# A change to a kernel

A Trainium2 kernel in Tile. Each change is traced through the code before it is run; then its result is given, and at the end why.

## The inputs

From the reference program:

~~~python
D_MODEL = 1024
BATCH = 1
SEQ = 1024
DEPTH = 1
DEC_BATCH = 1
DEC_SEQ = 32
PAST_LEN = 1024
CHUNK = 64
D_ATT = D_MODEL // 2
D_SSM = D_MODEL // 2
D_MIX = D_ATT + D_SSM
N_HEADS = D_ATT // 64
HEAD_DIM = 64
SSM_GROUP = 16
N_SSM_GROUPS = D_SSM // SSM_GROUP
STATE_DIM = 64
Q_BLOCK = 128
EPS = 1e-6
D_IN = 4 * D_ATT + 2 * D_SSM
kernel_name = 'hymba_s5_stickbreaking_stream_step'
~~~

The reference program's inputs, by name, type and shape:

~~~text
x_prompt: float32 [1, 1024, 1024]
x_sample: float32 [1, 32, 1024]
cache_k: float32 [1, 1, 1024, 8, 64]
cache_v: float32 [1, 1, 1024, 8, 64]
state_ssm_re: float32 [1, 1, 32, 64]
state_ssm_im: float32 [1, 1, 32, 64]
ln_g: float32 [1, 1024]
w_in: float32 [1, 1024, 3072]
ssm_a_re: float32 [1, 32, 64]
ssm_a_im: float32 [1, 32, 64]
ssm_log_dt: float32 [1, 32]
ssm_b_re: float32 [1, 32, 64, 16]
ssm_b_im: float32 [1, 32, 64, 16]
ssm_c_re: float32 [1, 32, 16, 64]
ssm_c_im: float32 [1, 32, 16, 64]
ssm_d: float32 [1, 512]
w_glu: float32 [1, 512, 512]
b_glu: float32 [1, 512]
g_att: float32 [1, 512]
g_ssm: float32 [1, 512]
w_out: float32 [1, 1024, 1024]
final_g: float32 [1024]
~~~

## The kernel

This version passes the check below. Parts that the changes do not touch are left out, as marked.

~~~python
import math
from contextlib import ExitStack
import concourse.bass as bass
import concourse.tile as tile
from concourse import mybir
from concourse._compat import with_exitstack
F32 = mybir.dt.float32
F32R = mybir.dt.float32r
BF = mybir.dt.bfloat16
I32 = mybir.dt.int32
AF = mybir.ActivationFunctionType
OP = mybir.AluOpType
D = 1024
TP = 1024
TS = 32
T = TP + TS
H = 8
KT = D // 128
EPS = 1e-6
TC = [(0, 256), (256, 384), (640, 416)]
# ... lines 21 to 26 stand in the diff
CW = 1057
RATIO = (0.55, 1.1, 1.1, 1.1, 1.1, 1.1, 1.1, 0.7)
VIRT = 1500.0
@with_exitstack
def hymba_step(ctx, tc, xT, xn, w_in, ln_g, kcT, vc, w_glu, b_glu, w_out, g_att, g_ssm, final_g,
               prm, h0, bmat, cvec, cbd, dsk, consts_in,
               y_out, kT_out, vT_out, st_out):
    nc = tc.nc
    const = ctx.enter_context(tc.tile_pool(name="const", bufs=1))
    big = ctx.enter_context(tc.tile_pool(name="big", bufs=1))
    wst = ctx.enter_context(tc.tile_pool(name="wst", bufs=2))
    dram = ctx.enter_context(tc.tile_pool(name="dram", bufs=1, space=bass.MemoryType.DRAM))
    psum = ctx.enter_context(tc.tile_pool(name="psum", bufs=1, space=bass.MemoryType.PSUM))
    ctx.enter_context(tc.manual_schedule())
    def pt(tag, n):
        return psum.tile([128, 512], F32, name=tag, tag=tag, bufs=n)
    def p_pj():
        return pt("pj", 2)
# ... lines 45 to 48 left out
    def p_pv():
        return pt("pv", 1)
    def act(out, in_, f=AF.Copy, **kw):
        nc.scalar.activation(out, in_, f, **kw)
    def tt(out, a, b, op, eng=None):
        (eng or nc.vector).tensor_tensor(out, a, b, op)
    def ts(out, a, s1, s2, o1, o2=None, eng=None):
        if o2 is None:
            (eng or nc.vector).tensor_scalar(out, a, s1, None, o1)
        else:
            (eng or nc.vector).tensor_scalar(out, a, s1, s2, o1, o2)
    lng = const.tile([128, KT], F32, name="lng")
    nc.sync.dma_start(lng, ln_g)
    xh = big.tile([128, KT, T], F32R, name="xh")
    xl = big.tile([128, KT, T], F32R, name="xl")
    raw_t, hi_t, lo_t = {}, {}, {}
    NWC = 24
    def w_load(ci):
        r = wst.tile([128, KT // 2, 128], F32, name="w_raw", bufs=1)
        nc.scalar.dma_start(r, w_in[ci // 2][:, KT // 2 * (ci % 2):KT // 2 * (ci % 2 + 1)])
        raw_t[ci] = r
    def w_split(ci, eng=None):
        if ci % 2 == 0:
            hi_t[ci // 2] = wst.tile([128, KT, 128], F32R, name="w_hi")
            lo_t[ci // 2] = wst.tile([128, KT, 128], F32R, name="w_lo")
        c = slice(KT // 2 * (ci % 2), KT // 2 * (ci % 2 + 1))
        h, l = hi_t[ci // 2][:, c], lo_t[ci // 2][:, c]
        act(h, raw_t[ci])
        tt(l, raw_t.pop(ci), h, OP.subtract, eng or nc.gpsimd)
    U0, GS0, Q0 = 0, 4, 8
# ... lines 79 to 85 left out
    mhalf = const.tile([128, 1], F32, name="mhalf")
    nc.vector.memset(mhalf, -0.5)
    gatt = const.tile([128, 4], F32, name="gatt")
    gssm = const.tile([128, 4], F32, name="gssm")
    bglu = const.tile([128, 4], F32, name="bglu")
    rsA = const.tile([128, 9], F32, name="rsA")
    rsS = const.tile([128, 9], F32, name="rsS")
    Q = {}
    def open_pair0():
        p0 = ctx.enter_context(tc.tile_pool(name="p0", bufs=1))
# ... lines 96 to 107 left out
        Q["sqA"] = p0.tile([128, T], F32, name="sqA")
    qB, kB, kL, vS = {}, {}, {}, {}
    kvst = ctx.enter_context(tc.tile_pool(name="kvst", bufs=2))
# ... lines 111 to 122 stand in the diff
        a_ = const.tile([128, 9], F32, name="sums1")
        b_ = const.tile([128, 9], F32, name="sums2")
        nc.vector.memset(s_, 1.0)
        for b in range(9):
            n = min(128, T - 128 * b)
            nc.tensor.matmul(pp[:n, b:b + 1], sq[:, 128 * b:128 * b + n], ones,
                             start=True, stop=True)
        nc.vector.tensor_copy(s_[:, 0:8], pp[:, 0:8])
        nc.vector.tensor_copy(s_[0:TS, 8:9], pp[0:TS, 8:9])
        rsqrt(rs, s_, 1.0 / 512, a_, b_)
    s2 = ExitStack()
    ss = s2.enter_context(tc.tile_pool(name="ss", bufs=1))
    pin = ss.tile([128, 3, 16], F32, name="pin")
    nc.sync.dma_start(pin, prm)
    xTr = xT.rearrange("(k p) t -> p k t", p=128)
    rsx = const.tile([128, T], F32, name="rsx")
    xin = tc.tile_pool(name="xin", bufs=1, side="right")
    xp = xin.__enter__()
    xr = {}
    def x_load(i):
        t0, n = TC[i]
        xr[i] = xp.tile([128, KT, n], F32, name=f"xr{i}")
        for k in range(0, KT, 4):
            nc.sync.dma_start(xr[i][:, k:k + 4], xTr[:, k:k + 4, t0:t0 + n])
    def x_split(i, k):
        t0, n = TC[i]
        c = xh[:, k, t0:t0 + n]
        act(c, xr[i][:, k], scale=lng[:, k:k + 1])
        nc.vector.scalar_tensor_tensor(xl[:, k, t0:t0 + n], xr[i][:, k], lng[:, k:k + 1], c,
# ... lines 152 to 168 stand in the diff
            nc.tensor.matmul(ps[:m, b:b + 1], sq[:, 0, 128 * b:128 * b + m], ones, start=True, stop=True)
            if m < 128:
                nc.vector.tensor_copy(rst[:m, 1, b0 + b:b0 + b + 1], ps[:m, b:b + 1])
                nb_ = b
            else:
                nb_ = b + 1
# ... lines 175 to 187 stand in the diff
        t0, n = TC[0]
        if h == 0:
            xr[0] = xp.tile([128, KT, n], F32, name="xr0")
        nc.scalar.dma_start(xr[0][:, c], xTr[:, c, t0:t0 + n])
# ... lines 192 to 194 left out
    nc.sync.dma_start(ident, consts_in[:, 0:128])
    cst = xp.tile([128, 160], F32, name="cst")
    nc.sync.dma_start(cst, consts_in[:, 128:288])
    nc.sync.dma_start(gatt, g_att)
    nc.sync.dma_start(gssm, g_ssm)
    nc.sync.dma_start(bglu, b_glu)
    nc.vector.memset(rst[:, 1], 1.0)
    for h in range(2):
        raw_t[h] = w0[:, 4 * h:4 * h + 4]
    for h in range(2):
        w_split(h, nc.vector)
        for k in range(4 * h, 4 * h + 4):
# ... lines 207 to 214 stand in the diff
            f[0] -= 1
        while later and later[0][0] <= 0:
            later.pop(0)[1]()
    def proj(ci, evac, bank=p_pj):
        wh, wl = hi_t.pop(ci), lo_t.pop(ci)
        for i, (t0, n) in enumerate(TC):
            ps = bank()
            for k in range(KT):
                for a, b, f in ((wh, xh, 0), (wh, xl, 1), (wl, xh, 2)):
                    nc.tensor.matmul(ps[:, :n], a[:, k], b[:, k, t0:t0 + n],
                                     start=(k == 0 and f == 0), stop=(k == KT - 1 and f == 2))
                if i < 2 and k == 4 and ci + 1 < NWC:
                    w_split(2 * ci + 2 + i)
                if k == 1 and i and 2 * ci + 2 + i < 2 * NWC:
                    w_load(2 * ci + 2 + i)
                yield 3 * (n + 6) / 2.4
                run_later()
            evac(i, t0, n, ps)
        yield 0.0
# ... lines 234 to 237 left out
    def flush():
        while later:
            run_later()
    def split_q(p, st):
        def evac(i, t0, n, ps):
            m = min(n, TP - t0)
            c = slice(t0, t0 + m)
# ... lines 245 to 248 left out
            tt(qa[64:128, c], qo[0:64, :m], qa[0:64, c], OP.subtract)
            tt(qb[0:64, c], qo[64:128, :m], qb[64:128, c], OP.subtract)
            if m < n:
                for hh in range(2):
                    r = slice(64 * hh, 64 * hh + 64)
                    s = 32 * (2 * (p % 2) + hh)
                    act(Q["BDh"][r, p, s:s + 32], qo[r, m:n])
                    tt(Q["BDl"][r, p, s:s + 32], qo[r, m:n], Q["BDh"][r, p, s:s + 32], OP.subtract)
        return evac
    def split_k(p, st):
        def evac(i, t0, n, ps):
            m = min(n, TP - t0)
            c = slice(t0, t0 + m)
            ko = scaled(i, t0, n, ps, st)
            nc.sync.dma_start(kT_out[p * 128:(p + 1) * 128, t0:t0 + n], ko[:, :n])
            ka, kb, kl = Q["K"], kB[p % 2], kL[p % 2]
# ... lines 265 to 274 left out
    def split_v(p, st):
        def evac(i, t0, n, ps):
            vo = scaled(i, t0, n, ps, st)
            nc.sync.dma_start(vT_out[p * 128:(p + 1) * 128, t0:t0 + n], vo[:, :n])
            def fin():
# ... lines 280 to 290 left out
            later.append([5, fin])
        return evac
    def stack_v(dst, src):
        for hh in range(2):
            act(dst[:, :, 192 * hh:192 * hh + 64], src[:, :, 64 * hh:64 * hh + 64])
        for hh in range(2):
            tt(dst[:, :, 64 + 64 * hh:128 + 64 * hh], src[:, :, 64 * hh:64 * hh + 64],
               dst[:, :, 192 * hh:192 * hh + 64], OP.subtract)
    def drain(g):
        for _ in g:
            pass
    def wout_gen():
        for k in range(KT):
            for c in (slice(0, 512), slice(512, 1024)):
                r = wst.tile([128, 512], F32, name="w_raw", bufs=1)
                nc.scalar.dma_start(r, w_out[:, k, c])
                yield 900.0
                act(xh[:, k, c], r)
                tt(xl[:, k, c], r, xh[:, k, c], OP.subtract, nc.gpsimd)
                yield 900.0
    with ExitStack() as s1:
        Y1 = {}
        def open_y1():
            nc.vector.tensor_copy(identb, ident)
            nc.vector.tensor_copy(maskb, cst)
            xin.__exit__(None, None, None)
            y1 = s1.enter_context(tc.tile_pool(name="y1", bufs=1, side="right"))
            Y1["y"] = y1.tile([128, 4, T], F32, name="y_nat")
            Y1["sq"] = y1.tile([128, T], F32, name="sqS")
# ... lines 320 to 331 stand in the diff
            n_p[0] += 1
            return P[:, n_p[0] - 1]
        gp = nc.gpsimd
        def stt(out, a, sc, b_, o1, o2):
            nc.vector.scalar_tensor_tensor(out, a, sc, b_, o1, o2)
        def exp_(out, x, t1, t2):
            ts(t1, x, 1.4426950408889634, MAGIC, OP.mult, OP.add, gp)
            ts(t1, t1, MAGIC, -126.0, OP.subtract, OP.max, gp)
            ts(t1, t1, 127.0, None, OP.min, None, gp)
            ts(t2, t1, -0.693359375, None, OP.mult, None, gp)
            tt(t2, t2, x, OP.add, gp)
            ts(out, t1, 2.12194440e-4, None, OP.mult, None, gp)
            tt(t2, t2, out, OP.add, gp)
            ts(out, t2, 1.0 / 5040, 1.0 / 720, OP.mult, OP.add, gp)
            for i in range(5, -1, -1):
                tt(out, out, t2, OP.mult, gp)
                ts(out, out, 1.0 / math.factorial(i), None, OP.add, None, gp)
            ts(t1, t1, 127.0, 8388608.0, OP.add, OP.mult, gp)
            ki = ss.tile([128, 16], I32, name="ki")
            gp.tensor_copy(ki, t1)
            tt(out, out, ki.bitcast(F32), OP.mult, gp)
        hpi = ss.tile([128, 1], F32, name="hpi")
        nc.vector.memset(hpi, math.pi / 2)
        def sincos(s_out, c_out, u, t1):
# ... lines 356 to 368 stand in the diff
        m8, ph, pl, p8 = pv(), pv(), pv(), pv()
        PWn = ss.tile([128, 16, 9], F32, name="PWn")
        are, aim, ldt = pin[:, 0], pin[:, 1], pin[:, 2]
        dt, mag, ang, fr, fi, w1, w2, w3, phi, den, x1, x2, sn, cs_, ar1 = [pv() for _ in range(15)]
        def params_a():
            exp_(dt, ldt, w1, w2)
            tt(ang, aim, dt, OP.mult, gp)
            ts(w1, ang, 1.0 / (2 * math.pi), MAGIC, OP.mult, OP.add, gp)
            ts(w1, w1, MAGIC, None, OP.subtract, None, gp)
            c1 = 6.28125
            c2 = 0.0019350051879882812
            c3 = 2 * math.pi - c1 - c2
            for c in (c1, c2, c3):
                ts(w2, w1, -c, None, OP.mult, None, gp)
                tt(ang, ang, w2, OP.add, gp)
            ts(phi, ang, 1.0 / (2 * math.pi), 0.5, OP.mult, OP.min, gp)
            ts(phi, phi, -0.5, None, OP.max, None, gp)
            tt(w3, are, dt, OP.mult, gp)
            exp_(mag, w3, w1, w2)
            tt(m8, mag, mag, OP.mult, gp)
            tt(m8, m8, m8, OP.mult, gp)
            tt(m8, m8, m8, OP.mult, gp)
            ts(p8, phi, 8.0, None, OP.mult, None, gp)
            ts(w1, p8, MAGIC, MAGIC, OP.add, OP.subtract, gp)
            tt(p8, p8, w1, OP.subtract, gp)
            ts(ph, p8, MAGIC / 4096, MAGIC / 4096, OP.add, OP.subtract, gp)
# ... lines 395 to 400 stand in the diff
            tt(den, x1, x2, OP.add)
            nc.vector.reciprocal(den, den)
            sincos(sn, cs_, phi, x1)
# ... lines 404 to 410 stand in the diff
                cm(PW[:, 0, :, s + 1:2 * s + 1], PW[:, 1, :, s + 1:2 * s + 1],
# ... lines 412 to 417 stand in the diff
            tt(x2, ai1, aim, OP.mult)
            tt(sn, ai1, are, OP.mult)
            tt(cs_, ar1, aim, OP.mult)
            tt(x1, x1, x2, OP.add)
# ... lines 422 to 477 stand in the diff
                for a in range(4):
# ... lines 479 to 484 stand in the diff
                nc.tensor.matmul(o, W[:, 0, a].rearrange("p j c -> p (j c)"), cb[:, 0, a],
                                 start=True, stop=False)
                nc.tensor.matmul(o, W[:, 1, a].rearrange("p j c -> p (j c)"), cb[:, 1, a],
# ... lines 488 to 493 stand in the diff
               dst[rr, 8 * m:8 * m + 8][:, None, :].to_broadcast([32, 16, 8]), OP.mult)
# ... lines 495 to 506 stand in the diff
            def evac(i, t0, n, ps):
                mm = min(n, TP - t0)
                for a, e, c in ((0, mm, t0 // 8), (mm, n, 129)):
                    if e > a:
                        tt(uj[:, :, c:c + (e - a) // 8], ps[:, a:e].rearrange("p (n j) -> p j n", j=8),
                           rsx[:, t0 + a:t0 + e].rearrange("p (n j) -> p j n", j=8), OP.mult)
                if i == 2:
# ... lines 514 to 528 stand in the diff
                for r in range(2):
                    for g2 in range(2):
                        nc.tensor.matmul(pb[g2 * 64:g2 * 64 + 64, r * NCH:(r + 1) * NCH],
# ... lines 532 to 571 stand in the diff
                for a in (a0, a0 + 1):
                    for g2 in range(2):
                        g = 2 * a + g2
                        o = py[g2][:, (a - a0) * NCH:(a - a0 + 1) * NCH]
                        r = slice(64 * g2, 64 * g2 + 64)
                        nc.tensor.matmul(o, Tg[:, :, g], U[:, g], start=True, stop=False)
                        for ri in range(2):
                            nc.tensor.matmul(o, V[r, ri, a].rearrange("p i c -> p (i c)"),
                                             S[r, ri, a, 0:NCH], start=False, stop=(ri == 1))
# ... lines 581 to 592 stand in the diff
                tg = Y1["g"][:, m, t0:t0 + n]
                act(tg, zo[:, :n], AF.Sigmoid)
                tt(tg, tg, zo[:, :n], OP.mult)
            return evac
        ev = {}
        def at_step(slot, k, f, *a):
# ... lines 599 to 632 stand in the diff
            gl = s1.enter_context(tc.tile_pool(name="gl", bufs=1, side="right"))
            G["p"] = gl
            G["h"] = gl.tile([128, 4, 512], F32R, name="wgh")
            G["l"] = gl.tile([128, 4, 512], F32R, name="wgl")
            for k in range(4):
                wgr = gl.tile([128, 512], F32, name="wgr")
# ... lines 639 to 646 stand in the diff
            t0, n = TC[i]
            gl = G["p"]
            yh = gl.tile([128, 4, NM], F32R, name="yh")
            yl = gl.tile([128, 4, NM], F32R, name="yl")
            act(yh[:, :, :n], Y1["y"][:, :, t0:t0 + n])
# ... lines 652 to 657 stand in the diff
                ps = p_z()
                for k in range(4):
                    for f, (a, b) in enumerate(((G["h"], yh), (G["h"], yl), (G["l"], yh))):
                        nc.tensor.matmul(ps[:, :n], a[:, k, m * 128:(m + 1) * 128], b[:, k, :n],
                                         start=(k == 0 and f == 0), stop=(k == 3 and f == 2))
                sg = G["p"].tile([128, NM], F32, name="sg", bufs=2)
                act(sg[:, :n], ps[:, :n], AF.Sigmoid, bias=bglu[:, m:m + 1])
                yv = Y1["y"][:, m, t0:t0 + n]
                tt(yv, yv, sg[:, :n], OP.mult)
                sq = Y1["sq"][:, t0:t0 + n]
                if m == 0:
                    act(sq, yv, AF.Square)
# ... lines 670 to 697 stand in the diff
    qB[1] = at.tile([128, TP], F32R, name="qB1")
    kB[1] = at.tile([128, TP], F32R, name="kB1")
    kL[1] = at.tile([128, TP], F32R, name="kL1")
    vS[1] = at.tile([128, 8, 256], F32R, name="vS1")
    NC_ = 2
    cbuf = [at.tile([128, CW], F32, name=f"cb{i}") for i in range(NC_)]
# ... lines 704 to 707 left out
    flags = set()
# ... lines 709 to 713 left out
    def z_tile(mms, width, dst, mask):
# ... lines 715 to 717 left out
        if mask is not None:
            nc.tensor.matmul(ps[:, width - mask.shape[1]:width], identb, mask, start=False, stop=True)
        act(dst[0], ps[:, :width], AF.Sigmoid, scale=-SC)
        act(dst[1], ps[:, :width], AF.Sigmoid, scale=SC)
    def beta(n):
        if n <= 512:
            return at.tile([128, 512], F32, name="betaS", bufs=2)
        return at.tile([128, CW - 1], F32, name="betaL", bufs=4)
# ... lines 726 to 728 left out
    def s1_unit(p, h, j, out):
        q = Q["A"] if h == 0 else qB[p % 2]
        k = Q["K"] if h == 0 else kB[p % 2]
        r = slice(64 * h, 64 * h + 64)
        nm = 256 * (j + 1)
        fin = None
        for t in (2 * j, 2 * j + 1):
            n = 128 * (t + 1)
            c, be = c_tile(), beta(n if t % 2 else n + 128)
            out.append(be)
            o = CW - 1 - n
            qs = slice(128 * t, 128 * t + 128)
            for s0 in range(0, nm, 512):
# ... lines 742 to 746 left out
                if fin is not None:
                    s1_fin(*fin)
                    fin = None
                yield 2 * (e - s0 + 6) / 2.4 + 55
            fin = c, be, n
# ... lines 752 to 758 left out
        return (at.tile([128, 512], F32R, name="wth", bufs=3), at.tile([128, 512], F32R, name="wtl", bufs=3))
# ... lines 760 to 813 left out
        c, be = c_tile(), beta(CW - 1)
# ... lines 815 to 894 left out
    def pipeline():
# ... lines 896 to 901 left out
        live = []
# ... lines 903 to 907 left out
        for i, u in enumerate(units + [None, None]):
            out = []
            if u is None:
                first = iter(())
                n1 = 0
            elif u[0] == "dec":
                first = decode_s1(u[1], out)
                n1 = 10
            else:
# ... lines 917 to 922 left out
                n1 = 2 * (1 + j // 2)
# ... lines 924 to 986 left out
    def weave(main, fill):
# ... lines 988 to 1003 left out
        for c in main:
# ... lines 1005 to 1010 left out
            while have > 0 and not wait[1]:
# ... lines 1012 to 1015 left out
        while not wait[1]:
            assert step() is not None or wait[1]
# ... lines 1018 to 1039 left out
    with ExitStack() as s4:
        ou = s4.enter_context(tc.tile_pool(name="ou", bufs=2))
# ... lines 1042 to 1045 left out
        O, X, S = {}, {}, {}
# ... lines 1047 to 1055 left out
        def split(b):
            n, _ = blk(b)
            S[b] = ou.tile([128, 8, 128], F32R, name="oh"), ou.tile([128, 8, 128], F32R, name="ol")
# ... lines 1059 to 1065 left out
        for b in range(9):
# ... lines 1067 to 1072 left out
            for hf in range(2):
                cs = slice(512 * hf, 512 * hf + 512)
                for br, rs in ((1, rsS), (0, rsA)):
                    ps = p_z() if br else p_pj()
                    for k in range(4):
                        kk = 4 * br + k
# ... lines 1079 to 1081 left out
                    nc.vector.scalar_tensor_tensor(y[:n, cs], ps[:n], rs[:n, b:b + 1],
                                                   (xx if br else y)[:n, cs], OP.mult, OP.add)
# ... lines 1084 to 1086 left out
            sq = ou.tile([128, D], F32, name="sqy")
            nc.scalar.activation(sq[:n], y[:n], AF.Square, accum_out=s2_[:n, 0:1])
# ... lines 1089 to 1091 left out
def _layout(i):
    import numpy as np
    f = np.float32
    A = {k: np.asarray(v) for k, v in i.items()}
    x = np.concatenate([A["x_prompt"][0], A["x_sample"][0]], 0)
    perm = np.concatenate([m * 128 + np.arange(128).reshape(8, 16).T.reshape(-1) for m in range(4)])
# ... lines 1098 to 1104 left out
    w_in = np.stack([a.reshape(8, 128, 128).transpose(1, 0, 2) for a in order])
    w_glu = A["w_glu"][0][perm][:, perm].reshape(4, 128, 512).transpose(1, 0, 2)
    wo = A["w_out"][0]
    w_out = np.concatenate([wo[:512], wo[512:][perm]], 0).reshape(8, 128, 1024).transpose(1, 0, 2)
    col = lambda a: a.reshape(-1, 128).T
    pair = lambda a: a.reshape(16, 2, 64).transpose(1, 2, 0).reshape(128, 16)
    prm = np.stack([pair(A["ssm_a_re"][0]), pair(A["ssm_a_im"][0]),
                    pair(np.repeat(A["ssm_log_dt"][0][:, None], 64, 1))], 1)
    h0 = np.stack([pair(A["state_ssm_re"][0, 0]), pair(A["state_ssm_im"][0, 0])], 1)
    pairc = lambda a: a.reshape(16, 2, 64, 16).transpose(1, 2, 0, 3).reshape(128, 16, 16)
    bmat = np.stack([pairc(A["ssm_b_re"][0]), pairc(A["ssm_b_im"][0])], 1)
    ct = [A[n][0].transpose(0, 2, 1) for n in ("ssm_c_re", "ssm_c_im")]
    cvec = np.stack([pairc(a) for a in ct], 1)
    cbd = np.zeros((128, 2, 16, 2, 16), f)
    for g2 in range(2):
# ... lines 1120 to 1131 stand in the diff
        "w_glu": w_glu, "b_glu": col(A["b_glu"][0][perm]), "w_out": w_out,
        "g_att": col(A["g_att"][0]), "g_ssm": col(A["g_ssm"][0][perm]), "final_g": A["final_g"],
        "prm": prm, "h0": h0, "bmat": bmat, "cvec": cvec, "cbd": cbd.reshape(128, 2, 16, 32),
        "dsk": dsk, "consts_in": cst,
    }
_OUTS = [("y_out", (T, D)), ("kT_out", (512, T)), ("vT_out", (512, T)), ("st_out", (128, 4, 16))]
def kernel(**inputs):
    import numpy as np
    import concourse.bacc as bacc
    from concourse.bass_utils import run_bass_kernel_spmd
    nc = bacc.Bacc("TRN2", target_bir_lowering=False, num_devices=1)
    arrays, args = {}, []
    for name, a in _layout(inputs).items():
        a = np.ascontiguousarray(a)
        arrays[f"in_{name}"] = a
        args.append(nc.dram_tensor(f"in_{name}", a.shape, mybir.dt.from_np(a.dtype), kind="ExternalInput").ap())
    for name, shape in _OUTS:
        args.append(nc.dram_tensor(name, shape, F32, kind="ExternalOutput").ap())
# ... lines 1150 to 1152 left out
    y, kT, vT, st = (np.asarray(r[n]) for n, _ in _OUTS)
    heads = lambda a, n: a.T.reshape(1, 1, n, 8, 64)
# ... lines 1155 to 1158 left out
    return tuple(np.ascontiguousarray(a) for a in out)
~~~

## The check

Each version is built for the chip and then run in the instruction-level simulator with its race detector on. The run must end, and the outputs must be finite and agree with the reference within bounds. A version can fail by a data race, a semaphore race, a deadlock, NaN or inf, wrong values, a read of memory that it has not written, or a refusal by the build. The simulator fills memory that was never written with NaN and refuses most reads of bytes that still belong to an earlier tile. Tile gives a tile its slot at its first write; tiles of one tag take their slots in the order in which the code first writes them, while other ready work may be reordered; a deadlock over slots is found when the kernel is built.

## Change 1, to the kernel above

~~~diff
--- before.py
+++ after.py
@@ -21,6 +21,12 @@
 NM = 416
 NCH = 133
 NB = 134
+NK = 25
+RSW = (2, 2, 2)
+RSS = (9, 12, 16)
+PST = 18
+TMB = 1
+WAIT = {"W": 2, "U": 8, "b": 2, "S": 2, "glu": 4}
 MAGIC = 12582912.0
 TURN = 6.2831845
 NEG = -1e30
@@ -111,12 +117,13 @@
     ssm_d = [dram.tile([128, T], F32, name=f"ssm_d{m}") for m in range(4)]
     att_d = [dram.tile([128, T], F32, name=f"att_d{m}") for m in range(4)]
     def rsqrt(out, src, inv_n, t1, t2):
-        stt = nc.vector.scalar_tensor_tensor
-        ts(t1, src, inv_n, EPS, OP.mult, OP.add)
-        tt(out, t1, mhalf[:t1.shape[0]].to_broadcast(list(t1.shape)), OP.pow, nc.gpsimd)
-        stt(t2, t1, -0.5, out, OP.mult, OP.mult)
-        tt(t2, t2, out, OP.mult)
-        stt(out, t2, 1.5, out, OP.add, OP.mult)
+        g = nc.gpsimd
+        ts(t1, src, inv_n, EPS, OP.mult, OP.add, g)
+        tt(out, t1, mhalf[:t1.shape[0]].to_broadcast(list(t1.shape)), OP.pow, g)
+        tt(t2, out, out, OP.mult, g)
+        tt(t2, t2, t1, OP.mult, g)
+        ts(t2, t2, -0.5, 1.5, OP.mult, OP.add, g)
+        tt(out, out, t2, OP.mult, g)
     def sums(rs, sq):
         pp = p_tr()
         s_ = const.tile([128, 9], F32, name="sums")
@@ -152,17 +159,19 @@
                                        OP.mult, OP.subtract)
     def x_sq(i):
         act(xr[i], xr[i], AF.Square)
-    def x_add(i):
-        sq = xr[i]
-        for h in (4, 2, 1):
-            tt(sq[:, 0:h], sq[:, 0:h], sq[:, h:2 * h], OP.add)
     rsc = const.tile([128, 9], F32, name="rsc")
     rst = const.tile([128, 2, 9], F32, name="rst")
     def x_rs(i):
         t0, n = TC[i]
         sq = xr[i]
+        x_sq(i)
+        yield 1
+        for h in (4, 2, 1):
+            tt(sq[:, 0:h], sq[:, 0:h], sq[:, h:2 * h], OP.add)
+            yield 1
         nb = (n + 127) // 128
         b0 = t0 // 128
+        yield RSW[i]
         ps = p_tr()
         for b in range(nb):
             m = min(128, n - 128 * b)
@@ -175,13 +184,15 @@
         nc.vector.tensor_copy(rst[:, 1, b0:b0 + nb_], ps[:, :nb_])
         c = slice(b0, b0 + nb)
         rsqrt(rsc[:, c], rst[:, 1, c], 1.0 / D, rst[:, 0, c], rst[:, 1, c])
+        yield 6
         pb = p_tr()
         for b in range(nb):
             m = min(128, n - 128 * b)
             nc.tensor.matmul(pb[:, 128 * b:128 * b + m], rsc[:m, b0 + b:b0 + b + 1].to_broadcast([m, 128]),
                              ident[:m, :m], start=True, stop=True)
         act(rsx[:, t0:t0 + n], pb[:, :n])
-    w0 = xp.tile([128, KT, 128], F32, name="w0")
+        done.add(f"rs{i}")
+    w0 = ss.tile([128, KT, 128], F32, name="w0", tag="U", bufs=2)
     for h in range(2):
         c = slice(4 * h, 4 * h + 4)
         nc.sync.dma_start(w0[:, c], w_in[0][:, c])
@@ -207,8 +218,29 @@
             x_split(0, k)
     for k in range(KT):
         x_split(1, k)
-    x_sq(0)
-    x_add(0)
+    tasks, done = [], set()
+    now = [0]
+    def spawn(g):
+        tasks.append([0, g])
+    def tick():
+        now[0] += 1
+        for t in list(tasks):
+            w = t[0]
+            if (w not in done) if isinstance(w, str) else (w > now[0]):
+                continue
+            try:
+                w = next(t[1])
+            except StopIteration:
+                tasks.remove(t)
+                continue
+            t[0] = w if isinstance(w, str) else now[0] + w
+    def p_c():
+        n_b[0] += 1
+        return p_pv() if n_b[0] % 3 == 2 else p_pj()
+    def after(f, m):
+        if m >= 0:
+            yield f"{f}{m}"
+    n_b = [0]
     later = []
     def run_later():
         for f in list(later):
@@ -320,12 +352,12 @@
             Y1["g"] = y1.tile([128, 4, T], F32, name="tgs")
         h0t = ss.tile([128, 2, 16], F32, name="h0t")
         nc.sync.dma_start(h0t, h0)
-        bm = ss.tile([128, 2, 16, 16], F32, name="bm", tag="E")
+        bm = ss.tile([128, 2, 16, 16], F32, name="bm", tag="Y")
         nc.sync.dma_start(bm, bmat)
         dst = ss.tile([128, 32], F32, name="dst")
         nc.sync.dma_start(dst, dsk)
-        kidx = ss.tile([128, NB], F32, name="kidx")
-        nc.sync.dma_start(kidx, consts_in[:, 288:288 + NB])
+        kidx = ss.tile([128, NK], F32, name="kidx")
+        nc.sync.dma_start(kidx, consts_in[:, 288:288 + NK])
         P = ss.tile([128, 24, 16], F32, name="P")
         n_p = [0]
         def pv():
@@ -356,13 +388,17 @@
             act(s_out, u, AF.Sin, scale=TURN)
             stt(t1, u, -1.0, u, OP.mult, OP.min)
             act(c_out, t1, AF.Sin, scale=TURN, bias=hpi)
-        def cm(ore, oim, ar, ai, br, bi, t, eng=None):
-            tt(ore, ar, br, OP.mult, eng)
-            tt(t, ai, bi, OP.mult, eng)
-            tt(ore, ore, t, OP.subtract, eng)
-            tt(oim, ar, bi, OP.mult, eng)
-            tt(t, ai, br, OP.mult, eng)
-            tt(oim, oim, t, OP.add, eng)
+        def cms(ore, oim, ar, ai, br, bi, t, eng=None, conj=False):
+            for o, a, b, c, d, f in ((ore, ar, br, ai, bi, conj), (oim, ar, bi, ai, br, not conj)):
+                tt(o, a, b, OP.mult, eng)
+                yield
+                tt(t, c, d, OP.mult, eng)
+                yield
+                tt(o, o, t, OP.add if f else OP.subtract, eng)
+                yield
+        def cm(*a):
+            for _ in cms(*a):
+                pass
         PW = ss.tile([128, 2, 16, 9], F32, name="PW")
         bb = ss.tile([128, 2, 16, 16], F32, name="bb")
         fin = ss.tile([128, 4, 16], F32, name="fin")
@@ -395,6 +431,7 @@
             tt(pl, p8, ph, OP.subtract, gp)
             gp.memset(PW[:, 0, :, 0:1], 1.0)
             gp.memset(PW[:, 1, :, 0:1], 0.0)
+            done.add("pa")
         def params_b():
             tt(x1, are, are, OP.mult)
             tt(x2, aim, aim, OP.mult)
@@ -404,7 +441,7 @@
             tt(PW[:, 0, :, 1], mag, cs_, OP.mult)
             tt(PW[:, 1, :, 1], mag, sn, OP.mult)
         def params_c():
-            t9 = ss.tile([128, 16, 8], F32, name="t9")
+            t9 = ss.tile([128, 16, 8], F32, name="t9", tag="Ms")
             for s in (1, 2, 4):
                 br = PW[:, 0, :, s:s + 1].to_broadcast([128, 16, s])
                 bi = PW[:, 1, :, s:s + 1].to_broadcast([128, 16, s])
@@ -412,6 +449,7 @@
                    PW[:, 0, :, 1:s + 1], PW[:, 1, :, 1:s + 1], br, bi, t9[:, :, :s], gp)
             ts(PWn, PW[:, 1], -1.0, None, OP.mult, None, gp)
         def params_d():
+            yield "pb"
             ai1 = PW[:, 1, :, 1]
             ts(ar1, PW[:, 0, :, 1], -1.0, None, OP.add)
             tt(x1, ar1, are, OP.mult)
@@ -422,56 +460,95 @@
             tt(x2, sn, cs_, OP.subtract)
             tt(fr, x1, den, OP.mult)
             tt(fi, x2, den, OP.mult)
-            tb = ss.tile([128, 16, 16], F32, name="tb", tag="rot_t")
+            tb = ss.tile([128, 16, 16], F32, name="tb", tag="tW")
             frb = fr[:, :, None].to_broadcast([128, 16, 16])
             fib = fi[:, :, None].to_broadcast([128, 16, 16])
-            cm(bb[:, 0], bb[:, 1], bm[:, 0], bm[:, 1], frb, fib, tb)
-        M = {}
-        def s_rot(m):
+            for _ in cms(bb[:, 0], bb[:, 1], bm[:, 0], bm[:, 1], frb, fib, tb):
+                yield 1
+            done.add("pd")
+        M = {m: {} for m in range(4)}
+        RT = ss.tile([128, 2, 16, NK], F32, name="RT")
+        def angles():
+            u = ss.tile([128, 16, NK], F32, name="ang_u", tag="bst")
+            v = ss.tile([128, 16, NK], F32, name="ang_v", tag="W")
+            sb = [128, 16, NK]
+            kb = kidx[:, None, :].to_broadcast(sb)
+            yield "pa"
+            tt(v, kb, p8[:, :, None].to_broadcast(sb), OP.mult)
+            yield 1
+            ts(v, v, MAGIC, MAGIC, OP.add, OP.subtract)
+            yield 1
+            tt(u, kb, ph[:, :, None].to_broadcast(sb), OP.mult)
+            yield 1
+            tt(u, u, v, OP.subtract)
+            yield 1
+            tt(v, kb, pl[:, :, None].to_broadcast(sb), OP.mult)
+            yield 1
+            tt(u, u, v, OP.add)
+            yield 1
+            ts(u, u, 0.5, -0.5, OP.min, OP.max)
+            yield 1
+            sincos(RT[:, 1], RT[:, 0], u, v)
+            params_b()
+            done.add("pb")
+            yield 2
+            params_c()
+            done.add("pc")
+        def s_tables(m):
+            z = M[m]
             g = slice(4 * m, 4 * m + 4)
-            rot = ss.tile([128, 2, 4, NB], F32, name="rot", bufs=2)
-            u = ss.tile([128, 4, NB], F32, name="rot_v")
-            v = ss.tile([128, 4, NB], F32, name="rot_t")
-            sb = [128, 4, NB]
-            kb = kidx[:, None, :].to_broadcast(sb)
-            tt(v, kb, p8[:, g][:, :, None].to_broadcast(sb), OP.mult)
-            ts(v, v, MAGIC, MAGIC, OP.add, OP.subtract)
-            tt(u, kb, ph[:, g][:, :, None].to_broadcast(sb), OP.mult)
-            tt(u, u, v, OP.subtract)
-            tt(v, kb, pl[:, g][:, :, None].to_broadcast(sb), OP.mult)
-            tt(u, u, v, OP.add)
-            ts(u, u, 0.5, -0.5, OP.min, OP.max)
-            sincos(rot[:, 1], rot[:, 0], u, v)
-            M[m] = {"rot": rot}
-        def s_tables(m):
-            e = nc.gpsimd
-            g = slice(4 * m, 4 * m + 4)
+            yield from after("V", m - 1)
+            yield from after("T", m - 1)
             cb = ss.tile([128, 2, 4, 32], F32, name="cb")
             nc.sync.dma_start(cb, cbd[:, :, g])
-            ts(cb[:, 1], cb[:, 1], -1.0, None, OP.mult)
             cv = ss.tile([128, 2, 4, 16], F32, name="cv")
             nc.sync.dma_start(cv, cvec[:, :, g])
-            ts(cv[:, 1], cv[:, 1], -1.0, None, OP.mult)
-            W = ss.tile([128, 2, 4, 8, 16], F32, name="W")
-            V = ss.tile([128, 2, 4, 8, 16], F32, name="V", bufs=2)
-            t = ss.tile([128, 4, 8, 16], F32, name="tW", tag="rot_t")
+            yield "pb"
+            yield from after("S", m - 1)
+            rot = z["rot"] = ss.tile([128, 2, 4, NB], F32, name="rot", bufs=2)
             tv = ss.tile([128, 4, 8, 16], F32, name="tV")
             sh = [128, 4, 8, 16]
+            far = [RT[:, r, g, 16:24][:, :, :, None].to_broadcast(sh) for r in range(2)]
+            near = [RT[:, r, g, 0:16][:, :, None, :].to_broadcast(sh) for r in range(2)]
+            ro = [rot[:, r, :, 0:128].rearrange("p q (a b) -> p q a b", b=16) for r in range(2)]
+            cm(ro[0], ro[1], far[0], far[1], near[0], near[1], tv, gp)
+            gp.tensor_copy(rot[:, :, :, 128], RT[:, :, g, 24])
+            gp.tensor_copy(rot[:, :, :, 129:NB], RT[:, :, g, 0:5])
+            dec = z["dec"] = ss.tile([128, 4, NB], F32, name="dec")
+            gp.tensor_copy(dec, m8[:, g][:, :, None].to_broadcast([128, 4, NB]))
+            gp.memset(dec[:, :, 0:1], 0.0)
+            gp.memset(dec[:, :, 129:130], 0.0)
+            done.add(f"rot{m}")
+            ts(cb[:, 1], cb[:, 1], -1.0, None, OP.mult, None, gp)
+            ts(cv[:, 1], cv[:, 1], -1.0, None, OP.mult, None, gp)
+            yield "pd"
+            yield from after("T", m - 1)
+            W = ss.tile([128, 2, 4, 8, 16], F32, name="W")
+            t = ss.tile([128, 4, 8, 16], F32, name="tW")
             pr = PW[:, 0, g, 0:8][:, :, ::-1][:, :, :, None].to_broadcast(sh)
             pi = PW[:, 1, g, 0:8][:, :, ::-1][:, :, :, None].to_broadcast(sh)
             xr_ = bb[:, 0, g][:, :, None, :].to_broadcast(sh)
             xi_ = bb[:, 1, g][:, :, None, :].to_broadcast(sh)
-            cm(W[:, 0], W[:, 1], pr, pi, xr_, xi_, t)
+            for _ in cms(W[:, 0], W[:, 1], pr, pi, xr_, xi_, t):
+                yield 1
+            z.update(cb=cb, W=W)
+            done.add(f"W{m}")
+            yield from after("Y", m - 2)
+            V = z["V"] = ss.tile([128, 2, 4, 8, 16], F32, name="V", bufs=2)
             pr = PW[:, 0, g, 1:9][:, :, ::-1][:, :, :, None].to_broadcast(sh)
             pi = PWn[:, g, 1:9][:, :, ::-1][:, :, :, None].to_broadcast(sh)
             xr_ = cv[:, 0][:, :, None, :].to_broadcast(sh)
             xi_ = cv[:, 1][:, :, None, :].to_broadcast(sh)
-            cm(V[:, 0], V[:, 1], pr, pi, xr_, xi_, tv, e)
-            M[m].update(cb=cb, W=W, V=V)
+            for _ in cms(V[:, 0], V[:, 1], pr, pi, xr_, xi_, tv, gp):
+                yield 1
+            done.add(f"V{m}")
         def s_mats(m):
             z = M[m]
-            W = z["W"]
-            cb = z["cb"]
+            yield f"W{m}"
+            yield WAIT["W"]
+            yield from after("S", m - 1)
+            yield from after("Y", m - TMB)
+            W, cb = z["W"], z["cb"]
             WT = ss.tile([128, 2, 4, 128], F32, name="WT")
             for r in range(2):
                 pp = p_tr()
@@ -479,6 +556,7 @@
                     nc.tensor.transpose(pp[:, a * 128:(a + 1) * 128],
                                         W[:, r, a].rearrange("p j c -> p (j c)"), ident)
                 act(WT[:, r], pp.rearrange("p (a b) -> p a b", a=4))
+                yield 1
             pm = p_tr()
             for a in range(4):
                 o = pm[:, a * 32:(a + 1) * 32]
@@ -488,6 +566,7 @@
                                  start=False, stop=True)
             Ms = ss.tile([128, 16, 8], F32, name="Ms")
             act(Ms, pm[:, :128].rearrange("p (g c) -> p c g", c=16))
+            yield 1
             dd = ss.tile([128, 16, 8], F32, name="dd")
             rr = slice(96, 128)
             tt(dd[rr], ident[rr, 112:128][:, :, None].to_broadcast([32, 16, 8]),
@@ -495,12 +574,13 @@
             tt(Ms[rr], Ms[rr], dd[rr], OP.add)
             md = dram.tile([128, 128], F32, name="md", bufs=2)
             nc.sync.dma_start(md, Ms.rearrange("p c g -> p (c g)"))
-            Tm = ss.tile([128, 8, 128], F32, name="Tm")
+            Tm = ss.tile([128, 8, 128], F32, name="Tm", bufs=TMB)
             nc.gpsimd.memset(Tm, 0.0)
             mdr = md.rearrange("(d c) n -> c d n", c=16)
             for j in range(8):
                 nc.sync.dma_start(Tm[16 * j:16 * j + 16, 0:8 - j], mdr[:, j:8])
             z.update(WT=WT, Tm=Tm)
+            done.add(f"T{m}")
         def u_evac(m):
             uj = ss.tile([128, 8, NCH], F32, name="uj", bufs=2)
             nc.gpsimd.memset(uj[:, :, 128:129], 0.0)
@@ -514,15 +594,24 @@
                     ud = dram.tile([8, 128, NCH], F32, name="ud", bufs=4)
                     nc.sync.dma_start(ud.rearrange("j p n -> p j n"), uj)
                     UD[m] = ud
+                    done.add(f"u{m}")
             return evac
         UD = {}
         def u_load(m):
+            yield f"u{m}"
+            yield from after("Y", m - 2)
+            yield 2
             U = ss.tile([128, 8, NCH], F32, name="U", bufs=2)
             nc.sync.dma_start(U, UD[m].rearrange("j (c g) n -> (j c) g n", g=8))
             M[m]["U"] = U
+            done.add(f"U{m}")
         def s_states(m):
             z = M[m]
-            U, WT, rot = z["U"], z["WT"], z["rot"]
+            yield f"T{m}"
+            yield f"U{m}"
+            yield from after("Y", m - 1)
+            yield WAIT["U"]
+            U, WT, rot, dec = z["U"], z["WT"], z["rot"], z["dec"]
             b = ss.tile([128, 2, 4, NB], F32, name="bst")
             for a in range(4):
                 pb = p_z()
@@ -532,40 +621,37 @@
                                          WT[:, r, a, g2 * 64:g2 * 64 + 64], U[:, 2 * a + g2],
                                          start=True, stop=True)
                 act(b[:, :, a, 1:NB], pb[:, :2 * NCH].rearrange("p (r n) -> p r n", r=2))
-            g = slice(4 * m, 4 * m + 4)
-            dec = ss.tile([128, 4, NB], F32, name="dec")
-            nc.vector.tensor_copy(dec, m8[:, g][:, :, None].to_broadcast([128, 4, NB]))
-            nc.vector.memset(dec[:, :, 0:1], 0.0)
-            nc.vector.memset(dec[:, :, 129:130], 0.0)
+                yield 1
             E = ss.tile([128, 2, 4, NB], F32, name="E")
-            t = ss.tile([128, 4, NB], F32, name="rot_t")
+            t = ss.tile([128, 4, NB], F32, name="st_t")
             n1 = slice(1, NB)
-            c, s = rot[:, 0, :, n1], rot[:, 1, :, n1]
-            br, bi = b[:, 0, :, n1], b[:, 1, :, n1]
-            tt(E[:, 0, :, n1], br, c, OP.mult)
-            tt(t[:, :, n1], bi, s, OP.mult)
-            tt(E[:, 0, :, n1], E[:, 0, :, n1], t[:, :, n1], OP.add)
-            tt(E[:, 1, :, n1], bi, c, OP.mult)
-            tt(t[:, :, n1], br, s, OP.mult)
-            tt(E[:, 1, :, n1], E[:, 1, :, n1], t[:, :, n1], OP.subtract)
-            nc.vector.memset(E[:, :, :, 0:1], 0.0)
-            for r in range(2):
-                nc.vector.tensor_copy(E[:, r, :, 129], h0t[:, r, 4 * m:4 * m + 4])
+            gp.memset(E[:, :, :, 0:1], 0.0)
+            yield WAIT["b"]
+            for _ in cms(E[:, 0, :, n1], E[:, 1, :, n1], rot[:, 0, :, n1], rot[:, 1, :, n1],
+                         b[:, 0, :, n1], b[:, 1, :, n1], t[:, :, n1], None, True):
+                yield 1
+            nc.vector.tensor_copy(E[:, :, :, 129], h0t[:, :, 4 * m:4 * m + 4])
             for r in range(2):
                 nc.vector.tensor_tensor_scan(E[:, r].rearrange("p a n -> p (a n)"),
                                              dec.rearrange("p a n -> p (a n)"),
                                              E[:, r].rearrange("p a n -> p (a n)"), 0.0,
                                              OP.mult, OP.add)
-            cm(b[:, 0], b[:, 1], E[:, 0], E[:, 1], rot[:, 0], rot[:, 1], t)
-            for r in range(2):
-                nc.vector.tensor_copy(fin[:, r, 4 * m:4 * m + 4], b[:, r, :, 128])
-                nc.vector.tensor_copy(fin[:, 2 + r, 4 * m:4 * m + 4], b[:, r, :, 133])
+                yield 1
+            for _ in cms(b[:, 0], b[:, 1], E[:, 0], E[:, 1], rot[:, 0], rot[:, 1], t):
+                yield 1
+            f4 = fin.rearrange("p (s r) g -> p s r g", r=2)
+            for i_, n in ((0, 128), (1, 133)):
+                gp.tensor_copy(f4[:, i_, :, 4 * m:4 * m + 4], b[:, :, :, n])
             z["S"] = b
+            done.add(f"S{m}")
         def s_out(m):
             z = M[m]
+            yield f"S{m}"
+            yield f"V{m}"
+            yield WAIT["S"]
             U, Tm, V, S = z["U"], z["Tm"], z["V"], z["S"]
             Tg = Tm.rearrange("p i (c g) -> p (i c) g", g=8)
-            Y = ss.tile([128, 8, NCH], F32, name="Y", tag="E")
+            Y = ss.tile([128, 8, NCH], F32, name="Y")
             Yv = Y.rearrange("p (a h) n -> p h a n", h=2)
             for a0 in (0, 2):
                 py = [p_z(), p_z()]
@@ -581,12 +667,14 @@
                 for g2 in range(2):
                     act(Yv[:, g2, a0:a0 + 2], py[g2][:, :2 * NCH].rearrange("p (g n) -> p g n", g=2),
                         AF.Gelu_apprx_tanh)
+                yield 1
             yd = dram.tile([128, 8, NCH], F32, name="yd", bufs=2)
             nc.sync.dma_start(yd, Y)
-            yj = ss.tile([128, 8, NCH], F32, name="uj", bufs=2)
+            yj = ss.tile([128, 8, NCH], F32, name="yj", tag="uj", bufs=2)
             nc.sync.dma_start(yj, yd.rearrange("(i c) g n -> (c g) i n", c=16))
             nc.gpsimd.tensor_copy(Y1["y"][:, m, 0:TP].rearrange("p (n i) -> p i n", i=8), yj[:, ::-1, 0:128])
             nc.gpsimd.tensor_copy(Y1["y"][:, m, TP:T].rearrange("p (n i) -> p i n", i=8), yj[:, ::-1, 129:133])
+            done.add(f"Y{m}")
         def gs_evac(m):
             def evac(i, t0, n, ps):
                 zo = scaled(i, t0, n, ps, kvst)
@@ -599,34 +687,28 @@
             ev.setdefault((slot, k), []).append((f, a))
         def slot(i, g):
             for k, _ in enumerate(g):
+                tick()
                 for f, a in ev.pop((i, k), []):
                     f(*a)
             assert not [e for e in ev if e[0] == i], ev
         for k in range(KT):
             at_step(0, k + 1, x_split, 2, k)
-        at_step(0, 8, x_sq, 1)
-        at_step(0, 8, x_add, 1)
-        at_step(0, 9, params_b)
-        at_step(0, 9, params_c)
-        at_step(0, 10, x_rs, 0)
-        at_step(0, 12, x_sq, 2)
-        at_step(0, 12, x_add, 2)
-        at_step(0, 20, x_rs, 1)
-        at_step(0, 21, params_d)
-        at_step(1, 2, x_rs, 2)
+        for i in range(3):
+            at_step(0, RSS[i], spawn, x_rs(i))
+        at_step(0, PST, spawn, angles())
+        at_step(0, PST, spawn, params_d())
         params_a()
         at_step(1, 8, open_y1)
-        at_step(1, 8, s_rot, 0)
-        at_step(1, 10, s_tables, 0)
+        at_step(0, 23, spawn, s_tables(0))
         for m in range(4):
-            at_step(m + 2, 0, u_load, m)
-            at_step(m + 2, 2, s_mats, m)
-            at_step(m + 2, 8, s_states, m)
+            at_step(m + 1, 0, spawn, u_load(m))
+            at_step(m + 1, 0, spawn, s_mats(m))
+            at_step(m + 1, 1, spawn, s_states(m))
             if m < 3:
-                at_step(m + 2, 12, s_rot, m + 1)
-                at_step(m + 2, 14, s_tables, m + 1)
-            at_step(m + 3, 6, s_out, m)
+                at_step(m + 2, 0, spawn, s_tables(m + 1))
+            at_step(m + 2, 0, spawn, s_out(m))
         def open_glu():
+            yield "Y3"
             nc.sync.dma_start(st_out, fin)
             s2.close()
             open_pair0()
@@ -639,8 +721,13 @@
                 nc.sync.dma_start(wgr, w_glu[:, k])
                 act(G["h"][:, k], wgr)
                 tt(G["l"][:, k], wgr, G["h"][:, k], OP.subtract)
+                yield 1
+            done.add("G")
         def lag(f):
-            return lambda *a: later.append([6, lambda: f(*a)])
+            def g(i, *a):
+                yield f"rs{i}"
+                f(i, *a)
+            return lambda *a: spawn(g(*a))
         G = {}
         YH = {}
         def glu_y(i):
@@ -652,6 +739,9 @@
             tt(yl[:, :, :n], Y1["y"][:, :, t0:t0 + n], yh[:, :, :n], OP.subtract)
             YH[i] = yh, yl
         def glu(i):
+            yield "G" if i == 0 else f"glu{i - 1}"
+            glu_y(i)
+            yield WAIT["glu"]
             t0, n = TC[i]
             yh, yl = YH[i]
             for m in range(4):
@@ -670,28 +760,35 @@
                 else:
                     act(sg[:, :n], yv, AF.Square)
                     tt(sq, sq, sg[:, :n], OP.add, nc.gpsimd)
-        def ssm_gate(m):
-            yv = Y1["y"][:, m]
-            nc.vector.scalar_tensor_tensor(yv, yv, gssm[:, m:m + 1], Y1["g"][:, m], OP.mult, OP.mult)
-            nc.sync.dma_start(ssm_d[m], yv)
-        at_step(6, 18, open_glu)
-        at_step(7, 4, glu_y, 0)
-        at_step(7, 16, glu, 0)
-        at_step(7, 18, glu_y, 1)
-        at_step(8, 10, glu, 1)
-        at_step(8, 12, glu_y, 2)
-        at_step(9, 4, glu, 2)
-        at_step(9, 20, lambda: sums(rsS, Y1["sq"]))
-        for m in range(4):
-            at_step(10, 4 + 4 * m, ssm_gate, m)
+                yield 2
+            done.add(f"glu{i}")
+        def ssm_gate():
+            yield "glu2"
+            for m in range(4):
+                yv = Y1["y"][:, m]
+                nc.vector.scalar_tensor_tensor(yv, yv, gssm[:, m:m + 1], Y1["g"][:, m], OP.mult, OP.mult)
+                nc.sync.dma_start(ssm_d[m], yv)
+                yield 2
+            sums(rsS, Y1["sq"])
+        at_step(6, 0, spawn, open_glu())
+        for i in range(3):
+            at_step(6, 0, spawn, glu(i))
+        at_step(6, 0, spawn, ssm_gate())
+        def until(f):
+            while f not in done:
+                assert tasks
+                tick()
         slot(0, proj(U0, lag(u_evac(0)), p_z))
         for m in range(1, 4):
-            slot(m, proj(U0 + m, u_evac(m)))
+            slot(m, proj(U0 + m, lag(u_evac(m)) if m == 1 else u_evac(m), p_c))
         for m in range(4):
-            slot(4 + m, proj(GS0 + m, gs_evac(m)))
+            slot(4 + m, proj(GS0 + m, gs_evac(m), p_c))
+        until("G")
         slot(8, proj(Q0, split_q(0, kvst)))
         slot(9, proj(Q0 + 1, split_k(0, kvst)))
         slot(10, proj(Q0 + 2, split_v(0, kvst)))
+        while tasks:
+            tick()
         flush()
     s3 = ctx.enter_context(ExitStack())
     at = s3.enter_context(tc.tile_pool(name="at", bufs=1))
@@ -1120,12 +1217,12 @@
         cbd[64 * g2:64 * g2 + 64, :, :, g2] = cvec[64 * g2:64 * g2 + 64]
     dsk = np.zeros((128, 32), f)
     dsk[112:128] = A["ssm_d"][0].reshape(32, 16).T
-    cst = np.zeros((128, 288 + NB), f)
+    cst = np.zeros((128, 288 + NK), f)
     cst[:, 0:128] = np.eye(128)
     r = np.arange(128)
     cst[:, 128:256] = np.where(r[None, :] >= r[:, None], NEG, 0.0)
     cst[:, 256:288] = np.where(r[None, :32] >= (r % 32)[:, None], NEG, 0.0)
-    cst[:, 288:] = np.concatenate([np.arange(129), np.arange(5)])
+    cst[:, 288:] = np.concatenate([np.arange(16), 16 * np.arange(9)])
     return {
         "xT": x.T, "xn": x, "w_in": w_in, "ln_g": col(A["ln_g"][0]),
         "kcT": A["cache_k"][0, 0].reshape(1024, 512).T, "vc": A["cache_v"][0, 0].reshape(1024, 512),
~~~

### Trace

1. The diff in order.
 - Constants NK, RSW, RSS, PST, TMB and WAIT appear.
 - `rsqrt` moves wholly to gpsimd.
 - `x_rs` becomes a generator that absorbs `x_sq` and the adds; it uses tag tr and ends with `rs{i}`.
 - `w0` moves from `xp` to `ss`, tag "U".
 - `tasks`/`tick`/`spawn`/`p_c`/`after` appear; `p_c` mixes tags pj and pv.
 - `bm` moves to tag "Y"; `kidx` shrinks to 25 columns.
 - `cm` gets a generator form `cms`; `t9` takes tag "Ms", `tb` tag "tW".
 - `angles` builds one table `RT` (scratch in tags "bst" and "W"); `s_rot` goes, and `s_tables` builds `rot` and `dec`.
 - `s_mats`, `u_load`, `s_states`, `s_out`, `glu` and `ssm_gate` become tasks; `lag` waits on `rs{i}`.
 - The host index row becomes 0..15 and 0,16..128.

2. `rsqrt`. For `x_rs`, t2 aliases src (`rst[:, 1, c]`). The source is read once, by `ts(t1, src, ...)`, before `tt(t2, out, out)` overwrites it. The result is out·(1.5 − 0.5·t1·out²), the same Newton step. Could gpsimd meet PSUM, which the Trainium skill's PSUM page forbids? `rst` and `s_` are SBUF copies made by VectorE and `s2_` is an SBUF tile, so no operand is PSUM. Rows above a partial block hold the 1.0 from `memset(rst[:, 1], 1.0)`.

3. Index tables. `kidx` has 16 + 9 = 25 columns, and `consts_in` has 288 + 25. `far` takes columns 16:24 (0,16..112), `near` 0:16, so column 16a+b gets angle 16a+b: first 0, middle 16·4+3 = 67, last 127. Column 128 copies RT 24, whose index is 128. Columns 129:134 copy RT 0:5, five values. All 134 are written. cos(a+b) and sin(a+b) follow from `cms` without conj. Quantised `ph` has a step of 2^-12, so 128·ph stays exact in fp32.

4. `cms` with conj=True in `s_states`: E0 = c·br + s·bi, E1 = c·bi − s·br, as the removed lines had. E column 0 comes from the memset; column 129 is replaced by `h0t` before the scans. b column 0 is not read until the final `cms` has written it. `fin` as (s r) puts the n=128 pair in rows 0,1 and the n=133 pair in rows 2,3: unchanged meaning.

5. Slot 0 timing; 25 ticks, k=0..24. `x_rs(0)` spawned at 9: square at 10, adds 11–13, bare wait at 14, matmuls at 16, `rs0` at 22. `x_rs(1)` from 12: matmuls at 19, `rs1` at slot 1 k=0. `x_rs(2)` from 16: square at 17, matmuls at 23, `rs2` at slot 1 k=4. Does the in-place square beat a split still reading xr[2]? `x_split(2, k)` runs at steps 1..8, so no. `open_y1` closes `xin` at slot 1 k=8; the last xr read is at slot 0 k=23, and `cst` is copied inside `open_y1`.

6. Slot 0 PSUM: banks come from `p_z`, opened at k=0, 8 and 16. The evacuation of i=0 waits for `rs0` and runs at k=23 (its task precedes `x_rs(0)` in the list). Three z tiles are therefore live at once. Is there a third z buffer? The definitions of `p_z` and `p_tr` are in lines left out. pj and pv take 3 of 8 banks, so five remain for those two; two z buffers would stall here, three would not. The printed lines do not decide it.

7. Slots 1–7 with `p_c`: each slot takes pj, pv, pj. In slot 1 the lagged i=0 runs about one tick after its spawn; the i=2 evacuation runs at slot 2 k=0 or 1, while slot 2's first pj takes the other, freed buffer. No third pj is needed.

8. Tag "uj", two buffers. uj0 and uj1 are memset at creation. uj2's memset comes at slot 2, after uj0's DMA (slot 1 k=4). uj3's comes at slot 3, after uj1's evacuation at the start of slot 2. Each yj lives from its load to its two copies without an intervening yield. No new tile precedes the last use of the one it replaces.

9. The other tags.
 - "U": `w0` is last read by the w_split loop before the slots; U(m) waits for Y{m-2}.
 - "Y": `bm` ends with `pd`, and the first Y follows S0.
 - "W"/"bst": the angle scratch ends at `sincos`, before `pb`; W waits for `pd`.
 - "Ms": `params_c` runs two ticks after `pb`; `pd` comes six after, so PW 2..8 are written before W reads them.
 - cb and W wait for T{m-1}; cv for V{m-1}; dec and WT for S{m-1}; b for Y{m-1}; Tm for Y{m-1} with TMB=1; V for Y{m-2}; rot for S{m-1} with two buffers.

10. Can the tasks wait in a circle? W0→T0→S0→Y0, then W1 needs S0, T0, V0; T1 needs Y0; S1 needs T1, Y0. All edges point backward, so `until("G")` ends. Y3 falls near the end of slot 7 or later, and `until` ticks on; p0 is open before slot 8. `ssm_gate` needs glu2, long after the gs evacuations, and `sums` still sees the full `sq`. `open_glu` closes `ss` only after Y3, with the `fin` DMA issued before.

11. Space. `ss` grows by RT 3200 and separate Y 4256, less about 1000; xin loses w0. Bytes per partition: ss 79296, y1 38016, big 67584, wst 18432, named const near 6000, about 209300. Usable space is about 208 KiB (212992) by the Trainium skill's SBUF page. About 3.6 KiB remain for `kvst`, whose tiles are in lines left out; two [128, 416] fp32 buffers would be 3328 and fit narrowly. The total cannot be closed exactly.

12. Weighing: arithmetic, tag order and task order all close. Two openings rest on unprinted lines: z buffers in slot 0 and the kvst size. Neither is shown as a fault. The riskiest new access is the third z tile at slot 0 k=16; for the shared tags, the closing lines are the `yield from after(...)` waits. The forecast is a pass, with a stall over z slots or a space refusal as remaining risks.

Verdict before the run: it passes the check (chance of passing: 73 in 100).

### Result

The version passed the check.

## Why change 1 passed

A near version deadlocked:

~~~text
DeadlockException: Deadlock detected!
Tile cb_849 (needed by I-850, InstDMACopy from kernel.py::501) is waiting for a slot of tag 'cb' (without tag= or offset=, a tile's tag is its name) of pool 'ss' (bufs=1); all of that tag's slots are held by cb_668.
Tile w_raw_915 (needed by I-916, InstDMACopy from kernel.py::74) is waiting for a slot of tag 'w_raw' (without tag= or offset=, a tile's tag is its name) of pool 'wst' (bufs=1); all of that tag's slots are held by w_raw_771.
[cut]
~~~

From that version to this one:

~~~diff
--- before.py
+++ after.py
@@ -498,4 +498,6 @@
             z = M[m]
             g = slice(4 * m, 4 * m + 4)
+            yield from after("V", m - 1)
+            yield from after("T", m - 1)
             cb = ss.tile([128, 2, 4, 32], F32, name="cb")
             nc.sync.dma_start(cb, cbd[:, :, g])
@@ -723,5 +725,8 @@
             done.add("G")
         def lag(f):
-            return lambda *a: later.append([6, lambda: f(*a)])
+            def g(i, *a):
+                yield f"rs{i}"
+                f(i, *a)
+            return lambda *a: spawn(g(*a))
         G = {}
         YH = {}
@@ -776,5 +781,5 @@
         slot(0, proj(U0, lag(u_evac(0)), p_z))
         for m in range(1, 4):
-            slot(m, proj(U0 + m, u_evac(m), p_c))
+            slot(m, proj(U0 + m, lag(u_evac(m)) if m == 1 else u_evac(m), p_c))
         for m in range(4):
             slot(4 + m, proj(GS0 + m, gs_evac(m), p_c))
~~~

The weak place is the one-buffer tags `cb` and `cv`, filled by DMA at the start of `s_tables(m)`. The last reads of `cb` are the matmuls in `s_mats`, emitted before `T{m}`; the last reads of `cv` are in the V products, before `V{m}`. The lines `yield from after("V", m - 1)` and `yield from after("T", m - 1)` put both ahead of the next DMA.

The near version lacked them. Counting ticks, `s_mats(0)` finishes in slot 1, before `s_tables(1)` is spawned. But `s_tables(2)` runs at slot 3 k=1, while `W1`, which `s_mats(1)` awaits, comes several ticks later. So the third `cb` is written ahead of the second one's matmuls. The deciding rule comes from the code's `bufs=1` and `manual_schedule` and from the message: a slot is not free until its tile's readers have run, and each engine issues its instructions in the order in which the code wrote them. `cb_849` waiting on `cb_668` fits m=2 against m=1; the message does not give m, so that pairing is likely. How `w_raw_915` joins the cycle is not shown.

The remaining waits, such as `after("S", m - 1)` for `dec` and `after("Y", m - 1)` for `bst`, order these tags the same way.

On a chip. No chip run of this version is shown, and a pass in the simulator leaves that open.

The trace in hindsight. Step 9 decided it: "cb and W wait for T{m-1}; cv for V{m-1}" names the very order whose lack deadlocked the near version, and step 10 finds no circle among the task names. Recounted, the `rs` ticks (k=22, slot 1 k=0, slot 1 k=4) and the `ss` growth hold.

Step 6 left the third z buffer open, resting on `p_z` in lines left out, and step 11 left the `kvst` size open. The pass settles both for this version: the build found room and no slot cycle. Step 12 ranked the z tile as riskiest, where the near run points to `cb`.

To carry over. When straight-line stages become interleaved tasks under `manual_schedule`, check for each one-buffer tag that the next tile is first written after the last read of the previous one, by a wait for a mark set after that read or by its place in the ticks, over every pair of iterations and not just the first.
